# A change to a kernel

A Trainium2 kernel in raw Bass. Each change is traced through the code before it is run; then its result is given, and at the end why.

## The inputs

From the reference program:

~~~python
D_MODEL = 2048
BATCH = 1
SEQ = 256
DEPTH = 1
HEAD_DIM = 64
SWA_Q_HEADS = D_MODEL // (2 * HEAD_DIM)
SWA_KV_HEADS = max(1, SWA_Q_HEADS // 8)
SWA_GROUP = SWA_Q_HEADS // SWA_KV_HEADS
SWA_WINDOW = 128
SWA_BLOCK = 128
MOBA_HEADS = D_MODEL // (2 * HEAD_DIM)
MOBA_BLOCK = 256
MOBA_TOPK = 3
MOBA_Q_CHUNK = 32
N_HEADS = SWA_Q_HEADS + MOBA_HEADS
D_SWA = SWA_Q_HEADS * HEAD_DIM
D_SWA_KV = SWA_KV_HEADS * HEAD_DIM
D_MOBA = MOBA_HEADS * HEAD_DIM
D_MIX = D_SWA + D_MOBA
D_QKV = D_SWA + 2 * D_SWA_KV + 3 * D_MOBA
SPLIT_POINTS = [D_SWA, D_SWA + D_SWA_KV, D_SWA + 2 * D_SWA_KV,
                D_SWA + 2 * D_SWA_KV + D_MOBA, D_SWA + 2 * D_SWA_KV + 2 * D_MOBA]
REL_BUCKETS = 32
REL_MAX_DISTANCE = 2048
N_GROUPS = 4
EXPERTS_PER_GROUP = 8
N_EXPERTS = N_GROUPS * EXPERTS_PER_GROUP
D_EXPERT = 512
EXPERT_TOPK = 2
EPS = 1e-6
NEG = -1e30
SCALE = 1.0 / math.sqrt(HEAD_DIM)
kernel_name = 'hybrid_swa_sink_moba_hmoe_adaln'
_drawn_inputs = setup_inputs
def setup_inputs(seed: int = 0) -> dict:
    key = jax.random.key(seed)
    ks = jax.random.split(key, 20)
    def nrm(k, shape, scale):
        return jax.random.normal(k, shape, jnp.float32) * scale
    d = D_MODEL
    return {
        'x': nrm(ks[0], (BATCH, SEQ, d), 1.0),
        'c': nrm(ks[1], (BATCH, d), 1.0),
        'rel_bias': nrm(ks[2], (REL_BUCKETS, N_HEADS), 0.5),
        'w_ada': nrm(ks[3], (DEPTH, d, 6 * d), 0.5 * d ** -0.5),
        'b_ada': nrm(ks[4], (DEPTH, 6 * d), 0.1),
        'norm1_g': 1.0 + nrm(ks[5], (DEPTH, d), 0.02),
        'norm2_g': 1.0 + nrm(ks[6], (DEPTH, d), 0.02),
        'w_qkv': nrm(ks[7], (DEPTH, d, D_QKV), d ** -0.5),
        'attn_sinks': nrm(ks[8], (DEPTH, SWA_Q_HEADS), 0.5),
        'swa_out_g': 1.0 + nrm(ks[9], (DEPTH, D_SWA), 0.02),
        'moba_out_g': 1.0 + nrm(ks[10], (DEPTH, D_MOBA), 0.02),
        'w_o': nrm(ks[11], (DEPTH, D_MIX, d), D_MIX ** -0.5),
        'w_group': nrm(ks[12], (DEPTH, d, N_GROUPS), d ** -0.5),
        'b_group': nrm(ks[13], (DEPTH, N_GROUPS), 0.01),
        'w_expert_router': nrm(ks[14], (DEPTH, d, N_EXPERTS), d ** -0.5),
        'b_expert_router': nrm(ks[15], (DEPTH, N_EXPERTS), 0.01),
        'w_gate': nrm(ks[16], (DEPTH, N_EXPERTS, d, D_EXPERT), d ** -0.5),
        'w_up': nrm(ks[17], (DEPTH, N_EXPERTS, d, D_EXPERT), d ** -0.5),
        'w_down': nrm(ks[18], (DEPTH, N_EXPERTS, D_EXPERT, d), D_EXPERT ** -0.5),
        'final_g': 1.0 + nrm(ks[19], (d,), 0.02),
    }
def setup_inputs(seed=0):
    import zlib
    import numpy as np
    out = dict(_drawn_inputs(seed))
    spreads = {}
    factors = {'norm1_g': 6.597,
     'norm2_g': 4.979,
     'attn_sinks': 8.0,
     'swa_out_g': 8.0,
     'moba_out_g': 8.0,
     'b_group': 8.0,
     'b_expert_router': 27.238,
     'final_g': 8.372}
    for name, (base, spread) in spreads.items():
        noise = np.random.default_rng([zlib.crc32(name.encode()), seed]).standard_normal(out[name].shape)
        drawn = base * np.exp(spread * noise) if base else spread * noise
        out[name] = __import__('jax').numpy.asarray(drawn.astype(out[name].dtype))
    for name, factor in factors.items():
        out[name] = (out[name] * factor).astype(out[name].dtype)
    return out
~~~

## The kernel

This version passes the check below. Parts that the changes do not touch are left out, as marked.

~~~python
import math
from contextlib import ExitStack
import numpy as np
import concourse.bass as bass
from concourse import mybir
F32 = mybir.dt.float32
I32 = mybir.dt.int32
ALU = mybir.AluOpType
ACT = mybir.ActivationFunctionType
AX = mybir.AxisListType
P = 128
D = 2048
T = 256
H = T // P
KT = D // P
# ... lines 16 to 22 left out
G, EPG = 4, 8
E = G * EPG
FE = 512
NR = G + E
SLOTS = 64
# ... lines 28 to 30 left out
SCALE = 1.0 / math.sqrt(HD)
RING = 8
SLOT = 4096
CW = 256
# ... lines 35 to 38 left out
UL = 384
EXP_CHUNKS = 6
# ... lines 41 to 47 left out
GROUP = ([(0, k) for k in range(4)] + [(1, k) for k in range(4)] + [(0, 4), (0, 5)] + [(2, k) for k in range(4)]
         + [(1, 4), (1, 5)] + [(3, k) for k in range(4)] + [(2, 4), (2, 5), (3, 4), (3, 5)])
GU_AT = [GROUP.index((i, 0)) for i in range(4)]
DN_AT = [GROUP.index((i, 4)) for i in range(4)]
GU_END = [k + 4 for k in GU_AT]
DN_END = [k + 2 for k in DN_AT]
C_ID, C_TRI, C_ONE = 0, P, 2 * P
C_IOTA = 3 * P
C_DG = C_IOTA + SLOTS
# ... lines 57 to 68 stand in the diff
    dist = 255 - np.arange(UL)
    line = np.zeros((BUCKETS, 2 * UL), np.float32)
    line[rel_bucket(dist), np.arange(UL)] = (dist >= 0)
# ... lines 72 to 76 left out
def stream_plan():
# ... lines 78 to 89 left out
    seen, free = {}, []
# ... lines 91 to 94 left out
def layer_kernel(nc, x, c, rel_bias, w_ada, b_ada, norm1_g, norm2_g, w_qkv, attn_sinks, swa_out_g,
# ... lines 96 to 99 left out
    PE0 = sum(who == "pe" for _, _, who in order)
    assert N0 % 2 == 0
    S0 = N0 % RING
    x_v = x[0].rearrange("(h p) n -> p h n", p=P)
# ... lines 104 to 107 left out
    gate_v = w_gate[0].rearrange("e (p t) n -> e p t n", t=KT)
    up_v = w_up[0].rearrange("e (p t) n -> e p t n", t=KT)
    down_v = w_down[0].rearrange("e (k p) n -> e p k n", p=P)
    u_scr = nc.dram_tensor("u_scr", [NH, UL], F32, kind="Internal").ap()
    m_scr = nc.dram_tensor("m_scr", [6, D], F32, kind="Internal").ap()
    with ExitStack() as ctx:
        def sb(name, n, dt=F32):
            return ctx.enter_context(nc.sbuf_tensor(name, [P, n], dt))
# ... lines 116 to 143 stand in the diff
        kTa = W[:, o:o + 2 * KVA * T].rearrange("p (b t) -> p b t", t=T)
        o += 2 * KVA * T
        L = W[:, o:o + 4 * 384].rearrange("p (b t) -> p b t", b=4)
# ... lines 147 to 153 left out
        g1b = W[:, 0:D]
        wr = W[:, o - 4 * T:o - 4 * T + KT * NR].rearrange("p (t n) -> p t n", n=NR)
        lgT = W[0:NR, o - 4 * T + KT * NR:o - 4 * T + KT * NR + T]
# ... lines 157 to 169 stand in the diff
        ones = cst[:, C_ONE:C_ONE + P]
        iota = cst[:, C_IOTA:C_IOTA + SLOTS]
# ... lines 172 to 178 stand in the diff
        g1T, goT, g2T = small(KT), small(KT), small(KT)
        g1goT = sm[:, at[0] - 3 * KT:at[0] - KT]
        A1, B1, A2, B2 = small(KT), small(KT), small(KT), small(KT)
        sink = small(NHA)
# ... lines 183 to 189 stand in the diff
        assert KT * NR + T + NR <= 4 * T
        rt_at = [RT0]
        def rt(*dims):
            n = int(np.prod(dims))
            v = W[:, rt_at[0]:rt_at[0] + n]
            rt_at[0] += n
            names = "abc"[:len(dims)]
            if len(dims) == 1:
                return v
            spec = "p (" + " ".join(names) + ") -> p " + " ".join(names)
            return v.rearrange(spec, **dict(zip(names, dims)))
# ... lines 201 to 209 stand in the diff
        pe_chunk = sem("pe_chunk")
        ab_ok = sem("ab_ok")
        brow_in = sem("brow_in")
        kz = sem("kz")
        u_ps, u_ok, u_out = sem("u_ps"), sem("u_ok"), sem("u_out")
        ss_ok, ms_ok, rt_ok, id_ok = sem("ss_ok"), sem("ms_ok"), sem("rt_ok"), sem("id_ok")
        tr_ps, tr_act, tr_dve = sem("tr_ps"), sem("tr_act"), sem("tr_dve")
        aff_act, aff_dve = sem("aff_act"), sem("aff_dve")
        silu_e, silu_c = sem("silu_e"), sem("silu_c")
        accd, mod_ps, mod_ok, mod_out, mod_in = sem("accd"), sem("mod_ps"), sem("mod_ok"), sem("mod_out"), sem("mod_in")
        qkv_ok = sem("qkv_ok")
        s_ps, lg_ok, nm_ok, p_ok, sum_ok = sem("s_ps"), sem("lg_ok"), sem("nm_ok"), sem("p_ok"), sem("sum_ok")
        pn_ok, pt_ps, pt_ok, y_ps, y_ok, sq_ok, yss_ps = (sem("pn_ok"), sem("pt_ps"), sem("pt_ok"), sem("y_ps"),
                                                          sem("y_ok"), sem("sq_ok"), sem("yss_ps"))
        yms_ok, yrt_ok, yn_ok = sem("yms_ok"), sem("yrt_ok"), sem("yn_ok")
        x1_ok, x1_ss, xr_ok = sem("x1_ok"), sem("x1_ss"), sem("xr_ok")
        rw_in = sem("rw_in")
        rl_ps, rl_ok, rt_ps, pos_ps, mem_ok, ge_in, ge_ok, e2_in, e2_ok = (
            sem("rl_ps"), sem("rl_ok"), sem("rt_ps"), sem("pos_ps"), sem("mem_ok"), sem("ge_in"),
            sem("ge_ok"), sem("e2_in"), sem("e2_ok"))
        routed = sem("routed")
        eq_ok, sel_ok = sem("eq_ok"), sem("sel_ok")
# ... lines 232 to 240 stand in the diff
        v_ch, a_ch = sem("v_ch"), sem("a_ch")
        def on_ring(eng, kind, i):
            n = number[kind, i]
            eng.wait_ge(landed[n % RING], 16 * (n // RING + 1))
# ... lines 245 to 247 left out
            def link(ins):
                n[0] += 1
                ins.then_inc(s, 1)
                eng.wait_ge(s, n[0])
# ... lines 252 to 262 left out
        def quadrant_rows(pt_):
            return bass.AP(b_ada.tensor, b_ada.offset + pt_ * D, [[512, 4], [0, 32], [1, 512]])
# ... lines 265 to 278 stand in the diff
            def load(n, dst, src):
                if n >= RING:
                    who, count = free_at[n - RING]
                    read_by(sp, who, count)
                sp.dma_start(dst, src).then_inc(landed[n % RING], 16)
            for n, (kind, i, _) in enumerate(order):
                s = slot(n % RING)
                if kind in ("ada", "adv"):
                    src = ada_v[:, 2 * i[1]:2 * i[1] + 2, i[0] * D:(i[0] + 1) * D]
# ... lines 288 to 290 left out
                elif kind == "bias":
                    if i == 0:
                        sp.wait_ge(u_out, 16)
                    src = bass.AP(u_scr.tensor, u_scr.offset + i * 16 * UL, [[1, P], [UL, 16], [1, T]])
# ... lines 295 to 299 left out
            def expert_chunk(e, k, s):
                if k < 4:
                    v = (gate_v, up_v)[k % 2]
                    t0 = (k // 2) * (KT // 2)
                    return (slot(s).rearrange("p (t n) -> p t n", n=FE), v[e, :, t0:t0 + KT // 2, :])
                return (slot(s).rearrange("p (t n) -> p t n", n=D), down_v[e, :, 2 * (k - 4):2 * (k - 4) + 2, :])
            for m in range(EXP_CHUNKS * E):
                if m < RING:
                    read_by(sp, *free_at[N0 + m - RING])
                else:
                    sp.wait_ge(pe_chunk, PE0 + m - RING + 1)
# ... lines 311 to 330 stand in the diff
                sp.dma_start(out_v[:, h, n0:n0 + D // 2], acc[:, h, n0:n0 + D // 2]).then_inc(o_out, 16)
            sp.wait_ge(o_out, 16 * 2 * H)
        @block.gpsimd
        def _(pool):
            pool.dma_start(line, line_d).then_inc(line_in, 16)
            pool.dma_start(relb, rel_bias).then_inc(line_in, 16)
# ... lines 337 to 342 stand in the diff
            for i, pt_ in enumerate(MADE[2:]):
                pool.wait_ge(mod_ok, i + 2 if i else 1)
# ... lines 345 to 350 stand in the diff
                    pool.dma_start(rb[:, G:NR], bass.AP(b_router.tensor, b_router.offset, [[0, P], [1, E]])).then_inc(rw_in, 16)
                pool.dma_start(brow, quadrant_rows(pt_)).then_inc(brow_in, 16)
                pool.wait_ge(mod_ok, i + 3)
                rows = bass.AP(mrow.tensor, mrow.offset, [[mrow.ap[0][0] * 32, 4], [1, 512]])
                pool.dma_start(m_scr[pt_].rearrange("(q n) -> q n", q=4), rows).then_inc(mod_out, 16)
                pool.wait_ge(mod_out, 16 * (i + 1))
# ... lines 357 to 367 stand in the diff
            act.wait_ge(c_in, 16)
            A.activation(cE, cT, ACT.Exp, scale=-1.0).then_inc(silu_e, 1)
            act.wait_ge(x_in, 16)
# ... lines 371 to 377 stand in the diff
                act.wait_ge(tr_ps, i + 1)
                A.activation(hT[:, 2 * i:2 * i + 2, :], PS[:, i % 4, :].rearrange("p (k t) -> p k t", k=2),
                             ACT.Copy).then_inc(tr_act, 1)
# ... lines 381 to 383 left out
            for t in range(0, KT, 2):
                A.activation(hT[:, t, :], hT[:, t, :], ACT.Identity, scale=A1[:, t:t + 1],
                             bias=B1[:, t:t + 1]).then_inc(aff_act, 1)
            for cc in range(QKV_CHUNKS):
                act.wait_ge(pe_chunk, 2 * ADA_CHUNKS + cc + 1)
                ps = PS[:, cc % 4, :]
                ps2 = ps.rearrange("p (b t) -> p b t", b=2)
                if cc < NQ or BQ <= cc < BK:
                    b0 = cc * CPB if cc < NQ else NHA // 2 + (cc - BQ) * CPB
                    back = bass.AP(ps.tensor, ps.offset + P - 1, [list(ps.ap[0]), [P, 2 * CPB], [-1, P]])
                    A.activation(qT[:, b0:b0 + CPB, :].rearrange("p b (h t) -> p (b h) t", h=H), back, ACT.Copy,
                                 scale=SCALE).then_inc(qkv_ok, 1)
# ... lines 396 to 402 left out
                elif cc < BV:
                    b0 = (cc - BK) * CPB
                    for r in range(2):
                        dst = kTb[64 * r:64 * r + 64, 2 * b0 + r:2 * b0 + r + 3:2, :]
# ... lines 407 to 411 left out
            def exps(h):
                act.wait_ge(nm_ok, h + 1)
                A.activation(L[:, h % 4, 0:T], L[:, h % 4, 0:T], ACT.Exp, bias=nmx[:, h, 0:1],
                             accum_out=psum_[:, h, 0:1])
                last = A.activation(L[:, h % 4, T:384], L[:, h % 4, T:384], ACT.Exp, bias=nmx[:, h, 1:2],
                                    accum_out=psum_[:, h, 1:2])
# ... lines 418 to 425 left out
            def squares(b):
# ... lines 427 to 429 left out
                A.activation(sq[:, b % 2 * T:(b % 2 + 1) * T], yT[:, b, :], ACT.Square).then_inc(sq_ok, 1)
# ... lines 431 to 438 left out
                    squares((h - 5) // 2)
            act.wait_ge(yms_ok, 1)
# ... lines 441 to 447 stand in the diff
                    last = A.activation(sq[:, h * CW:(h + 1) * CW], x1[:, h, cc * CW:(cc + 1) * CW],
                                        ACT.Square, accum_out=part[:, h, cc:cc + 1])
# ... lines 450 to 453 left out
            A.activation(rstd, rstd, ACT.Sqrt).then_inc(rt_ok, 1)
            act.wait_ge(ab_ok, 2)
            for i in range(0, KT // 2, 2):
                act.wait_ge(tr_ps, KT // 2 + i + 1)
                for r in range(2):
                    t = 2 * i + r
                    last = A.activation(h2T[:, t, :], PS[:, i % 4, r * T:(r + 1) * T], ACT.Identity,
                                        scale=A2[:, t:t + 1], bias=B2[:, t:t + 1])
                last.then_inc(tr_act, 1)
            act.wait_ge(rl_ps, 1)
            A.activation(lgT, PS[0:NR, 4, 0:T], ACT.Copy).then_inc(rl_ok, 1)
            act.wait_ge(ge_in, 1)
# ... lines 466 to 515 stand in the diff
                A.activation(rstd[:, h:h + 1], rstd[:, h:h + 1], ACT.Sqrt).then_inc(f_r, 1)
        @block.vector
        def _(dve):
# ... lines 519 to 527 left out
            V.tensor_tensor(u_sb, PS[0:NH, 7, 0:UL], line[:, UL:2 * UL], ALU.add).then_inc(u_ok, 1)
            dve.wait_ge(ss_ok, H)
            V.tensor_scalar(rstd, ssum, 1.0 / D, EPS, ALU.mult, ALU.add).then_inc(ms_ok, 1)
# ... lines 531 to 684 left out
            by_group(R_mem, R_t8).then_inc(mem_ok, 1)
# ... lines 686 to 695 left out
            link(V.tensor_tensor(R_o1, R_o1, R_o2, ALU.add))
            link(by_group(gates, R_o1))
            dve.wait_ge(pos_ps, 1)
# ... lines 699 to 719 stand in the diff
                for k in range(2 * 4):
                    h, ch = k // 4, k % 4
                    dve.wait_ge(sc_ps, 8 * p + k + 1)
                    a = acc[:, h, 512 * ch:512 * ch + 512]
# ... lines 724 to 796 stand in the diff
                link(V.reduce_sum(ssum[:, h:h + 1], part[:, h, 0:4], axis=AX.X))
                V.tensor_scalar(rstd[:, h:h + 1], ssum[:, h:h + 1], 1.0 / D, EPS, ALU.mult, ALU.add).then_inc(f_rt, 1)
                dve.wait_ge(f_r, h + 1)
                link(V.reciprocal(rstd[:, h:h + 1], rstd[:, h:h + 1]))
                for n0 in (0, D // 2):
                    a = acc[:, h, n0:n0 + D // 2]
                    V.scalar_tensor_tensor(a, a, rstd[:, h:h + 1], fgb[:, n0:n0 + D // 2], ALU.mult, ALU.mult).then_inc(o_ok, 1)
        @block.tensor
        def _(pe):
            mm = nc.tensor.matmul
            pe.wait_ge(line_in, 32)
            mm(PS[0:NH, 7, 0:UL], relb, line[:, 0:UL], start=True, stop=True).then_inc(u_ps, 1)
            def transposes(rows, done_act, done_dve):
                for i in range(KT // 2):
                    if i >= 4:
                        pe.wait_ge(tr_act, done_act(i - 4))
                        if done_dve(i - 4):
                            pe.wait_ge(tr_dve, done_dve(i - 4))
                    for r in range(2):
                        for h in range(H):
                            last = mm(PS[:, i % 4, r * T + h * P:r * T + (h + 1) * P],
                                      rows(h, 2 * i + r), idr[:, h * P:(h + 1) * P],
                                      start=True, stop=True)
                    last.then_inc(tr_ps, 1)
            pe.wait_ge(vrow_in, 48)
            pe.wait_ge(cst_in, 16)
# ... lines 823 to 829 stand in the diff
                    pe.wait_ge(landed[j], 16 * i + 16)
                    w = slot(j).rearrange("p (t n) -> p t n", t=2)
# ... lines 832 to 835 left out
                    last.then_inc(pe_chunk, 1)
# ... lines 837 to 913 left out
            for cc in range(WO_CHUNKS):
# ... lines 915 to 923 left out
                last.then_inc(pe_chunk, 1)
# ... lines 925 to 931 left out
            last.then_inc(rl_ps, 1)
            sum_part(3)
            pe.wait_ge(rl_ok, 1)
            for h in range(H):
# ... lines 936 to 947 stand in the diff
                return s
            def scatter(p):
                pe.wait_ge(selT_ok, p + 1)
                pe.wait_ge(yd_ok, 4 * p + 4)
                for k in range(8):
                    h, ch = k // 4, k % 4
                    pe.wait_ge(acc_ok, 8 * p + max(1, k))
                    mm(PS[:, 6 + k % 2, :], selT[:, h * P:(h + 1) * P], yd[:, 512 * ch:512 * ch + 512],
                       start=True, stop=True).then_inc(sc_ps, 1)
            def sel_transpose(p, pi):
# ... lines 958 to 976 stand in the diff
                        w = ring[:, s * SLOT:(s + 2) * SLOT].rearrange("p (m t n) -> p m t n", m=2, n=FE)
                        for t in range(KT // 2):
# ... lines 979 to 985 stand in the diff
                    pe.wait_ge(hid_ok, 4 * g + i + 1)
                    for b in range(2):
                        last = nc.tensor.transpose(PS[:, 3, b * P:(b + 1) * P], hid[:, b * P:(b + 1) * P], ident)
                    last.then_inc(hd_ps, 1)
                def down(i):
# ... lines 991 to 993 left out
                    for j in range(2):
                        w = slot(chunk_at(g, DN_AT[i] + j)).rearrange("p (b n) -> p b n", b=2)
                        for b in range(2):
                            for i2 in range(2):
                                for q in range(2):
                                    ch = 2 * i2 + q
                                    last = mm(PS[64 * q:64 * q + 64, 4 + i2, :], hidT[:, b, 64 * j:64 * j + 64],
# ... lines 1001 to 1006 stand in the diff
                down(0)
# ... lines 1008 to 1014 left out
                down(2)
# ... lines 1016 to 1055 stand in the diff
def kernel(**inputs):
    import numpy as _np
# ... lines 1058 to 1073 left out
~~~

## The check

Each version is built for the chip and then run in the instruction-level simulator with its race detector on. The run must end, and the outputs must be finite and agree with the reference within bounds. A version can fail by a data race, a semaphore race, a deadlock, NaN or inf, wrong values, a read of memory that it has not written, or a refusal by the build. The simulator fills memory that was never written with NaN and refuses most reads of bytes that still belong to an earlier tile.

## Change 1, to the kernel above

~~~diff
--- before.py
+++ after.py
@@ -57,12 +57,15 @@
 C_DE = C_DG + G
 C_REV = C_DE + EPG
 C_N = C_REV + P
+PAIRS = 2 * T
+ROUNDS = T // SLOTS
 def constants():
-    c = np.zeros((P, C_N), np.float32)
+    c = np.zeros((P, C_N + PAIRS), np.float32)
     c[:, C_ID:C_ID + P] = np.eye(P)
     c[:, C_TRI:C_TRI + P] = np.triu(np.ones((P, P)), 1)
     c[:, C_ONE:C_ONE + P] = 1.0
     c[:, C_IOTA:C_IOTA + SLOTS] = np.arange(SLOTS)
+    c[:, C_N:C_N + PAIRS] = np.arange(PAIRS)
     c[:, C_DG:C_DG + G] = np.arange(G, 0, -1)
     c[:, C_DE:C_DE + EPG] = np.arange(EPG, 0, -1)
     c[:, C_REV:C_REV + P] = np.eye(P)[::-1]
@@ -116,28 +119,30 @@
         def sem(name):
             return ctx.enter_context(nc.semaphore(name))
         ring = sb("ring", RING * SLOT)
-        r1 = sb("r1", H * D)
-        r2 = sb("r2", H * D)
+        r12 = sb("r12", 2 * H * D + SLOTS)
+        r1, r2 = r12[:, 0:H * D], r12[:, H * D:2 * H * D]
         r3 = sb("r3", H * D)
         W = sb("W", 7424)
         cst = sb("cst", C_N)
         vrow = sb("vrow", P)
-        gy = sb("gy", H * CW)
+        gysq = sb("gysq", H * CW + 2 * T)
+        gy, sq = gysq[:, 0:H * CW], gysq[:, H * CW:H * CW + 2 * T]
         idr = sb("idr", H * P)
-        sq = sb("sq", 2 * T)
-        sm = sb("sm", 640)
+        sm = sb("sm", 576)
         ovi = sb("ovi", 1, I32)
+        base_i = sb("base_i", ROUNDS * E, I32)
         PS = ctx.enter_context(nc.psum_tensor("PS", [P, 8, 512], F32))
         def slot(s):
             return ring[:, s * SLOT:(s + 1) * SLOT]
-        x1 = r1[:, :].rearrange("p (h n) -> p h n", h=H)
-        qT = r1[:, :].rearrange("p (b t) -> p b t", t=T)
-        hT = r2[:, :].rearrange("p (k t) -> p k t", t=T)
+        x0 = r1.rearrange("p (h n) -> p h n", h=H)
+        qT = r1.rearrange("p (b t) -> p b t", t=T)
+        hT = r2.rearrange("p (k t) -> p k t", t=T)
         yT = hT
         kTb = r3[:, :].rearrange("p (b t) -> p b t", t=T)
-        h2T = kTb
-        acc = r3[:, :].rearrange("p (h n) -> p h n", h=H)
-        fgb = r2[:, 0:D]
+        h2T = qT
+        x1 = r3[:, :].rearrange("p (h n) -> p h n", h=H)
+        acc = x1
+        hTc = r12[:, 0:KT * PAIRS].rearrange("p (k n) -> p k n", n=PAIRS)
         VW = (KVA + NHB) * HD
         v_sb = W[:, 0:H * VW].rearrange("p (h n) -> p h n", h=H)
         o = H * VW
@@ -157,13 +162,16 @@
         RT0 = o
         yd = W[:, 0:D]
         EQ = W[:, 2048:2560].rearrange("p (h n) -> p h n", h=H)
-        selr = W[:, 2560:3072].rearrange("p (h n) -> p h n", h=H)
-        selg = W[:, 3072:3584].rearrange("p (h n) -> p h n", h=H)
-        selT = W[:, 3584:3840]
-        ex, den, rc, sg, hid = [W[:, 3840 + T * i:3840 + T * (i + 1)] for i in range(5)]
+        selg = W[:, 3584:4096].rearrange("p (h n) -> p h n", h=H)
+        selT = W[:, 4096:4352]
+        ex, hid = [W[:, 4352 + T * i:4352 + T * (i + 1)] for i in range(2)]
         hidT = W[:, 5120:5376].rearrange("p (b n) -> p b n", b=2)
         g2b = W[:, 5376:5376 + D]
         junk = W[:, 0:D]
+        hE = [v.rearrange("p (k n) -> p k n", n=SLOTS) for v in (gysq[:, :], W[:, 2560:3584])]
+        iota_pairs = W[:, 6400:6400 + PAIRS]
+        selc = W[:, 0:2 * PAIRS].rearrange("p (h n) -> p h n", h=H)
+        cntT = W[0:E, 2 * PAIRS:2 * PAIRS + P]
         ident = cst[:, C_ID:C_ID + P]
         rev = cst[:, C_REV:C_REV + P]
         tri = cst[:, C_TRI:C_TRI + P]
@@ -172,7 +180,7 @@
         at = [0]
         def small(n):
             at[0] += n
-            assert at[0] <= 640
+            assert at[0] <= 576
             return sm[:, at[0] - n:at[0]]
         ssum, rstd = small(H), small(H)
         cT, cE = small(KT), small(KT)
@@ -183,7 +191,6 @@
         nmx, psum_, rden = (small(NH * 2).rearrange("p (h t) -> p h t", t=2) for _ in range(3))
         esink = small(NHA * 2).rearrange("p (h t) -> p h t", t=2)
         part = small(H * WO_CHUNKS).rearrange("p (h c) -> p h c", h=H)
-        over = small(H * E).rearrange("p (h e) -> p h e", h=H)
         posx, gatex = (small(H * (E + 4)).rearrange("p (h e) -> p h e", h=H) for _ in range(2))
         posm, gates = posx[:, :, 0:E], gatex[:, :, 0:E]
         rb = W[:, RT0 - 4 * T + KT * NR + T:RT0 - 4 * T + KT * NR + T + NR]
@@ -201,9 +208,10 @@
         R_lg, R_goh, R_t4, R_ge, R_x = rt(H, NR), rt(H, G), rt(H, G), rt(H, G), rt(H, G, EPG)
         R_in, R_in2, R_o1, R_o2, R_t8 = (rt(H, EPG) for _ in range(5))
         R_gm, R_v1, R_v2, R_m, R_e2, R_w1 = (rt(H) for _ in range(6))
-        R_mem = rt(H, E)
-        F_h = slot(6).rearrange("p (k t) -> p k t", t=T)
-        F_ex, F_hid, F_hT, F_y = (slot(7)[:, i * FE:(i + 1) * FE] for i in range(4))
+        R_mem, R_dst = rt(H, E), rt(H, E)
+        R_d1, R_d2 = rt(H), rt(H)
+        FG = (S0 + EXP_CHUNKS * E - RING) % RING
+        fgb, sqr = slot(FG)[:, 0:D], r12[:, 0:512]
         x_in, cst_in, small_in, line_in = sem("x_in"), sem("cst_in"), sem("small_in"), sem("line_in")
         c_in, brow1_in, vrow_in, vec_ps, mc_ps, mc_ok = (sem(n) for n in ("c_in", "brow1_in", "vrow_in", "vec_ps", "mc_ps", "mc_ok"))
         landed = [sem(f"landed{s}") for s in range(RING)]
@@ -232,9 +240,9 @@
         ga_ps, hg_act, hg_dve = sem("ga_ps"), sem("hg_act"), sem("hg_dve")
         ex_ok, silu_st, hid_ok, hd_ps, hidT_ok = sem("ex_ok"), sem("silu_st"), sem("hid_ok"), sem("hd_ps"), sem("hidT_ok")
         st_ps, selT_ok, yd_ok, sc_ps, acc_ok = sem("st_ps"), sem("selT_ok"), sem("yd_ok"), sem("sc_ps"), sem("acc_ok")
-        fb_in, fb_up, fb_ex, fb_hid, fb_tps, fb_tok, fb_dn, fb_acc, fb_ht, fb_hps, fb_link = (
-            [sem(f"fb{i}") for i in range(11)])
-        fb_y = sem("fb_y")
+        cnt_ps, cnt_ok, base_ps, base_ok, gat_ok, win_ok, pairs_in, pad_ok, shift_ok = (
+            sem("cnt_ps"), sem("cnt_ok"), sem("base_ps"), sem("base_ok"), sem("gat_ok"), sem("win_ok"),
+            sem("pairs_in"), sem("pad_ok"), sem("shift_ok"))
         fg_in = sem("fg_in")
         fin_in, f_ss, f_ms, f_rt, f_r, o_ok, o_out = (sem("fin_in"), sem("f_ss"), sem("f_ms"), sem("f_rt"),
                                                     sem("f_r"), sem("o_ok"), sem("o_out"))
@@ -265,14 +273,14 @@
         @block.sync
         def _(sp):
             sp.dma_start(cT, c[0].rearrange("(p t) -> p t", t=KT)).then_inc(c_in, 16)
-            sp.dma_start(cst[:, :], cst_d).then_inc(cst_in, 16)
+            sp.dma_start(cst[:, :], cst_d[:, 0:C_N]).then_inc(cst_in, 16)
             for pt_, dst in ((SH1, brow), (SC1, sq[:, :])):
                 sp.dma_start(dst, quadrant_rows(pt_)).then_inc(brow1_in, 16)
             sp.dma_start(vrow[0:KT, :], norm1_g[0].rearrange("(t p) -> t p", p=P)).then_inc(vrow_in, 16)
             for i, v in enumerate((swa_out_g, moba_out_g)):
                 sp.dma_start(vrow[KT + i * KT // 2:KT + (i + 1) * KT // 2, :],
                              v[0].rearrange("(t p) -> t p", p=P)).then_inc(vrow_in, 16)
-            sp.dma_start(x1, x_v).then_inc(x_in, 16)
+            sp.dma_start(x0, x_v).then_inc(x_in, 16)
             def read_by(sp, who, count):
                 s, each = {"pe": (pe_chunk, 1), "dve": (accd, 2), "bias": (lg_ok, NH // 2), "x": (xr_ok, 1)}[who]
                 sp.wait_ge(s, each * count)
@@ -311,20 +319,23 @@
                 i, k = GROUP[m % 24]
                 dst, src = expert_chunk(4 * (m // 24) + i, k, (S0 + m) % RING)
                 sp.dma_start(dst, src).then_inc(landed[(S0 + m) % RING], 16)
-            sp.wait_ge(pe_chunk, PE0 + EXP_CHUNKS * E)
+            def final_gain():
+                sp.dma_start(fgb, bass.AP(final_g.tensor, final_g.offset, [[0, P], [1, D]])).then_inc(fg_in, 16)
+            sp.wait_ge(pe_chunk, PE0 + EXP_CHUNKS * E - RING + 1)
+            final_gain()
             sp.wait_ge(routed, 1)
             n_over = sp.value_load(ovi[0:1, 0:1], min_val=0, max_val=1)
             with sp.If(n_over > 0):
-                with sp.Fori(0, E) as e:
-                    sp.wait_ge(fb_dn, 8 * e + 1)
-                    for k in range(4):
-                        v = (gate_v, up_v)[k % 2]
-                        t0 = (k // 2) * (KT // 2)
-                        sp.dma_start(slot(k).rearrange("p (t n) -> p t n", n=FE),
-                                     v[e, :, t0:t0 + KT // 2, :]).then_inc(fb_in, 16)
-                    for k in range(2):
-                        sp.dma_start(slot(4 + k).rearrange("p (t n) -> p t n", n=D),
-                                     down_v[e, :, 2 * k:2 * k + 2, :]).then_inc(fb_in, 16)
+                sp.wait_ge(fg_in, 16)
+                with sp.Fori(1, ROUNDS) as r:
+                    with sp.Fori(0, E // 4) as g:
+                        for m in range(24):
+                            sp.wait_ge(pe_chunk, PE0 + EXP_CHUNKS * E * r + 24 * g + m - RING + 1)
+                            i, k = GROUP[m]
+                            dst, src = expert_chunk(bass.ds(4 * g + i, 1), k, (S0 + m) % RING)
+                            sp.dma_start(dst, src).then_inc(landed[(S0 + m) % RING], 16)
+                sp.wait_ge(pe_chunk, PE0 + ROUNDS * EXP_CHUNKS * E)
+                final_gain()
             for k in range(2 * H):
                 h, n0 = k // 2, k % 2 * (D // 2)
                 sp.wait_ge(o_ok, k + 1)
@@ -337,6 +348,7 @@
             pool.dma_start(g2T, norm2_g[0].rearrange("(p t) -> p t", t=KT)).then_inc(small_in, 16)
             pool.dma_start(sink, bass.AP(attn_sinks.tensor, attn_sinks.offset, [[0, P], [1, NHA]])).then_inc(small_in, 16)
             nc.gpsimd.memset(r3[:, :], 0.0).then_inc(kz, 1)
+            nc.gpsimd.memset(r12[:, KT * PAIRS:KT * PAIRS + SLOTS], 0.0).then_inc(pad_ok, 1)
             nc.gpsimd.memset(W[:, H * VW:H * VW + 2 * KVA * T], 0.0).then_inc(kz, 1)
             pool.wait_ge(u_ok, 1)
             pool.dma_start(u_scr, u_sb).then_inc(u_out, 16)
@@ -345,6 +357,7 @@
                 if pt_ == G2:
                     pool.wait_ge(y_ok, NH // 2)
                     pool.dma_start(g1b, bass.AP(m_scr.tensor, m_scr.offset + G1 * D, [[0, P], [1, D]])).then_inc(mod_in, 16)
+                    pool.dma_start(iota_pairs, cst_d[:, C_N:C_N + PAIRS]).then_inc(pairs_in, 16)
                     pool.dma_start(wr[:, :, 0:G], w_group[0].rearrange("(p t) n -> p t n", t=KT)).then_inc(rw_in, 16)
                     pool.dma_start(wr[:, :, G:NR], w_router[0].rearrange("(p t) n -> p t n", t=KT)).then_inc(rw_in, 16)
                     pool.dma_start(rb[:, 0:G], bass.AP(b_group.tensor, b_group.offset, [[0, P], [1, G]])).then_inc(rw_in, 16)
@@ -357,11 +370,26 @@
                 if pt_ not in (G1, G2):
                     dst = {SH2: B2, SC2: A2}[pt_]
                     pool.dma_start(dst, m_scr[pt_].rearrange("(p t) -> p t", t=KT)).then_inc(mod_in, 16)
-            pool.wait_ge(rl_ps, 1)
-            nc.gpsimd.tensor_copy(r3[:, :], r1[:, :]).then_inc(acc_ok, 1)
+            pool.wait_ge(gat_ok, H)
             pool.dma_start(g2b, bass.AP(m_scr.tensor, m_scr.offset + G2 * D, [[0, P], [1, D]])).then_inc(fin_in, 16)
-            pool.wait_ge(pe_chunk, PE0 + 24 * (E // 4 - 1) + GU_END[3])
-            pool.dma_start(fgb, bass.AP(final_g.tensor, final_g.offset, [[0, P], [1, D]])).then_inc(fg_in, 16)
+            def windows(r, g):
+                for i in range(4):
+                    first = pool.value_load(base_i[0:1, bass.ds(E * r + 4 * g + i, 1)], min_val=0, max_val=PAIRS)
+                    free = GU_END[i - 2] if i > 1 else GU_END[i + 2] - 24
+                    pool.wait_ge(pe_chunk, PE0 + EXP_CHUNKS * E * r + 24 * g + free)
+                    span = bass.AP(hTc.tensor, hTc.offset + first, [list(hTc.ap[0]), [PAIRS, KT], [1, SLOTS]])
+                    nc.gpsimd.tensor_copy(hE[i % 2], span).then_inc(win_ok, 1)
+            pool.wait_ge(pad_ok, 1)
+            pool.wait_ge(base_ok, ROUNDS)
+            pool.wait_ge(hg_act, KT // 2)
+            pool.wait_ge(hg_dve, KT // 2)
+            with pool.Fori(0, E // 4) as g:
+                windows(0, g)
+            n_over = pool.value_load(ovi[0:1, 0:1], min_val=0, max_val=1)
+            with pool.If(n_over > 0):
+                with pool.Fori(1, ROUNDS) as r:
+                    with pool.Fori(0, E // 4) as g:
+                        windows(r, g)
         @block.scalar
         def _(act):
             A = nc.scalar
@@ -371,7 +399,7 @@
             for h in range(H):
                 if h:
                     act.wait_ge(ss_ok, h)
-                A.activation(junk, x1[:, h, :], ACT.Square, accum_out=ssum[:, h:h + 1]).then_inc(ss_ok, 1)
+                A.activation(junk, x0[:, h, :], ACT.Square, accum_out=ssum[:, h:h + 1]).then_inc(ss_ok, 1)
             act.wait_ge(ms_ok, 1)
             A.activation(rstd, rstd, ACT.Sqrt).then_inc(rt_ok, 1)
             for i in range(0, KT // 2, 2):
@@ -441,7 +469,7 @@
             A.activation(sq[:, :], sq[:, :], ACT.Sqrt).then_inc(yrt_ok, 1)
             act.wait_ge(s_ps, NH)
             xs = on_ring(act, "x", 0)
-            A.activation(r1[:, :], xs, ACT.Copy).then_inc(xr_ok, 1)
+            A.activation(r3[:, :], xs, ACT.Copy).then_inc(xr_ok, 1)
             for cc in range(WO_CHUNKS):
                 act.wait_ge(x1_ok, cc + 1)
                 for h in range(H):
@@ -466,50 +494,47 @@
             A.activation(R_ge, R_ge, ACT.Exp).then_inc(ge_ok, 1)
             act.wait_ge(e2_in, 1)
             A.activation(R_e2, R_e2, ACT.Exp).then_inc(e2_ok, 1)
-            def hg_evac(g):
-                for i in range(0, KT // 2, 2):
-                    act.wait_ge(ga_ps, 8 * g + i + 1)
-                    for t in (2 * i, 2 * i + 1):
-                        last = A.activation(hT[:, t, :], PS[:, 2, t % 2 * T:(t % 2 + 1) * T], ACT.Identity,
-                                            scale=A2[:, t:t + 1], bias=B2[:, t:t + 1])
-                    last.then_inc(hg_act, 1)
+            act.wait_ge(cnt_ps, 1)
+            A.activation(cntT, PS[0:E, 6, 0:P], ACT.Copy).then_inc(cnt_ok, 1)
+            for t in range(0, KT, 2):
+                act.wait_ge(ga_ps, t + 1)
+                A.activation(hTc[:, t, :], PS[:, t % 4, :], ACT.Identity, scale=A2[:, t:t + 1],
+                             bias=B2[:, t:t + 1]).then_inc(hg_act, 1)
             def selT_evac(p):
                 act.wait_ge(st_ps, p + 1)
                 A.activation(selT, PS[:, 2, 0:T], ACT.Copy).then_inc(selT_ok, 1)
-            with act.Fori(0, E // 4) as g:
-                hg_evac(g)
+            def expert_group(q):
                 def exp_gate(i):
-                    act.wait_ge(pe_chunk, PE0 + 24 * g + GU_END[i])
+                    act.wait_ge(pe_chunk, PE0 + 24 * q + GU_END[i])
                     if i:
-                        act.wait_ge(hid_ok, 4 * g + i)
+                        act.wait_ge(hid_ok, 4 * q + i)
                     A.activation(ex, PS[:, i % 2, 0:T], ACT.Exp, scale=-1.0).then_inc(ex_ok, 1)
                 def hidT_evac(i):
-                    act.wait_ge(hd_ps, 4 * g + i + 1)
+                    act.wait_ge(hd_ps, 4 * q + i + 1)
                     A.activation(hidT, PS[:, 3, 0:T].rearrange("p (b n) -> p b n", b=2), ACT.Copy).then_inc(hidT_ok, 1)
                 exp_gate(0)
-                selT_evac(2 * g)
+                selT_evac(2 * q)
                 exp_gate(1)
                 hidT_evac(0)
                 exp_gate(2)
                 hidT_evac(1)
                 exp_gate(3)
                 hidT_evac(2)
-                selT_evac(2 * g + 1)
+                selT_evac(2 * q + 1)
                 hidT_evac(3)
+            with act.Fori(0, E // 4) as g:
+                expert_group(g)
             act.wait_ge(routed, 1)
             n_over = act.value_load(ovi[0:1, 0:1], min_val=0, max_val=1)
             with act.If(n_over > 0):
-                with act.Fori(0, E) as e:
-                    for h in range(H):
-                        act.wait_ge(fb_up, 2 * e + h + 1)
-                        A.activation(F_ex, PS[:, 0, :], ACT.Exp, scale=-1.0).then_inc(fb_ex, 1)
-                        act.wait_ge(fb_tps, 2 * e + h + 1)
-                        A.activation(F_hT, PS[:, 2, :], ACT.Copy).then_inc(fb_tok, 1)
-                act.wait_ge(fb_acc, 8 * E)
+                with act.Fori(1, ROUNDS) as r:
+                    with act.Fori(0, E // 4) as g:
+                        expert_group(E // 4 * r + g)
+                act.wait_ge(acc_ok, 4 * E * ROUNDS + 1)
             for h in range(H):
                 for ch in range(4):
                     act.wait_ge(acc_ok, 8 * (E // 2 - 1) + 4 * h + ch + 2)
-                    A.activation(F_ex, acc[:, h, 512 * ch:512 * ch + 512], ACT.Square,
+                    A.activation(sqr, acc[:, h, 512 * ch:512 * ch + 512], ACT.Square,
                                  accum_out=part[:, h, ch:ch + 1]).then_inc(f_ms, 1)
                     act.wait_ge(f_ms, 4 * h + ch + 1)
                 act.wait_ge(f_rt, h + 1)
@@ -699,21 +724,35 @@
             link(V.scalar_tensor_tensor(posm, PS[:, 7, 0:H * E].rearrange("p (h e) -> p h e", h=H), 1.0, R_mem,
                                         ALU.add, ALU.mult))
             link(V.tensor_scalar(posm, posm, -1.0, None, ALU.add))
-            link(V.scalar_tensor_tensor(over, posm, float(SLOTS), gates, ALU.is_ge, ALU.mult))
             link(V.reduce_max(R_m[:, 0:1], PS[:, 7, H * E:(H + 1) * E], axis=AX.X))
             link(V.tensor_scalar(R_m[:, 1:2], R_m[:, 0:1], float(SLOTS), None, ALU.is_gt))
             V.tensor_copy(ovi[:, :], R_m[:, 1:2]).then_inc(routed, 1)
+            dve.sem_inc(acc_ok, 1)
+            dve.wait_ge(base_ps, 1)
+            first = PS[:, 7, 3 * E:4 * E]
+            link(V.tensor_tensor(R_dst, posm, first.unsqueeze(1).to_broadcast([P, H, E]), ALU.add))
+            link(V.tensor_tensor(R_dst, R_dst, R_mem, ALU.mult))
+            link(V.reduce_max(R_d1, R_dst, axis=AX.X))
+            link(V.reduce_sum(R_d2, R_dst, axis=AX.X))
+            link(V.tensor_tensor(R_d2, R_d2, R_d1, ALU.subtract))
+            dve.wait_ge(pairs_in, 16)
+            for h in range(H):
+                link(V.tensor_scalar(selc[:, h], iota_pairs, R_d1[:, h:h + 1], None, ALU.is_equal))
+                link(V.scalar_tensor_tensor(selc[:, h], iota_pairs, R_d2[:, h:h + 1], selc[:, h], ALU.is_equal, ALU.max))
+                V.tensor_scalar(selc[:, h], selc[:, h], rstd[:, h:h + 1], None, ALU.mult).then_inc(gat_ok, 1)
+            for r in range(ROUNDS):
+                V.tensor_scalar(base_i[:, E * r:E * (r + 1)], first, float(SLOTS * r), float(PAIRS), ALU.add,
+                                ALU.min).then_inc(base_ok, 1)
             dve.wait_ge(routed, 1)
-            def build_sel(g):
+            def build_sel(g, n):
                 shape = [P, 4, SLOTS]
                 for h in range(H):
                     pos4 = posx[:, h, bass.ds(4 * g, 4)].unsqueeze(2).to_broadcast(shape)
                     V.tensor_tensor(EQ[:, h].rearrange("p (e s) -> p e s", e=4), pos4,
                                     iota.unsqueeze(1).to_broadcast(shape), ALU.is_equal).then_inc(eq_ok, 1)
-                dve.wait_ge(eq_ok, 2 * g + 2)
+                dve.wait_ge(eq_ok, 2 * n + 2)
                 for h in range(H):
                     gt4 = gatex[:, h, bass.ds(4 * g, 4)].unsqueeze(2).to_broadcast(shape)
-                    V.tensor_scalar(selr[:, h], EQ[:, h], rstd[:, h:h + 1], None, ALU.mult).then_inc(sel_ok, 1)
                     V.tensor_tensor(selg[:, h].rearrange("p (e s) -> p e s", e=4),
                                     EQ[:, h].rearrange("p (e s) -> p e s", e=4), gt4, ALU.mult).then_inc(sel_ok, 1)
             def acc_add(p):
@@ -724,73 +763,53 @@
                     V.tensor_tensor(a, a, PS[:, 6 + k % 2, :], ALU.add).then_inc(acc_ok, 1)
             def silu_up(g, i):
                 dve.wait_ge(ex_ok, 4 * g + i + 1)
-                V.tensor_scalar_add(den, ex, 1.0).then_inc(silu_st, 1)
+                V.tensor_scalar_add(ex, ex, 1.0).then_inc(silu_st, 1)
                 dve.wait_ge(silu_st, 12 * g + 3 * i + 1)
-                V.reciprocal(rc, den).then_inc(silu_st, 1)
+                V.reciprocal(ex, ex).then_inc(silu_st, 1)
                 dve.wait_ge(silu_st, 12 * g + 3 * i + 2)
-                V.tensor_tensor(sg, rc, PS[:, i % 2, 0:T], ALU.mult).then_inc(silu_st, 1)
+                V.tensor_tensor(ex, ex, PS[:, i % 2, 0:T], ALU.mult).then_inc(silu_st, 1)
                 dve.wait_ge(silu_st, 12 * g + 3 * i + 3)
                 if i:
                     dve.wait_ge(hd_ps, 4 * g + i)
-                V.tensor_tensor(hid, sg, PS[:, i % 2, T:2 * T], ALU.mult).then_inc(hid_ok, 1)
+                V.tensor_tensor(hid, ex, PS[:, i % 2, T:2 * T], ALU.mult).then_inc(hid_ok, 1)
             def result(g, i):
                 dve.wait_ge(pe_chunk, PE0 + 24 * g + DN_END[i])
-                if i == 0:
-                    dve.wait_ge(fin_in, 16)
                 ydv = yd.rearrange("p (i q n) -> p i q n", i=2, q=2)
                 g2v = g2b.rearrange("p (i q n) -> p i q n", i=2, q=2)
                 for q in range(2):
                     rows = slice(64 * q, 64 * q + 64)
                     V.tensor_tensor(ydv[64 * (i % 2):64 * (i % 2) + 64, :, q, :], PS[rows, 4:6, :],
                                     g2v[rows, :, q, :], ALU.mult).then_inc(yd_ok, 1)
-            build_sel(0)
+            build_sel(0, 0)
+            for t in range(1, KT, 2):
+                dve.wait_ge(ga_ps, t + 1)
+                V.tensor_scalar(hTc[:, t, :], PS[:, t % 4, :], A2[:, t:t + 1], B2[:, t:t + 1], ALU.mult,
+                                ALU.add).then_inc(hg_dve, 1)
+            dve.wait_ge(fin_in, 16)
+            def expert_group(g, q, n):
+                silu_up(q, 0)
+                silu_up(q, 1)
+                result(q, 0)
+                silu_up(q, 2)
+                result(q, 1)
+                acc_add(2 * q)
+                silu_up(q, 3)
+                result(q, 2)
+                dve.wait_ge(st_ps, 2 * q + 2)
+                build_sel(g + 1, n + 1)
+                result(q, 3)
+                acc_add(2 * q + 1)
             with dve.Fori(0, E // 4) as g:
-                for i in range(1, KT // 2, 2):
-                    dve.wait_ge(ga_ps, 8 * g + i + 1)
-                    for t in (2 * i, 2 * i + 1):
-                        last = V.tensor_scalar(hT[:, t, :], PS[:, 3, t % 2 * T:(t % 2 + 1) * T], A2[:, t:t + 1],
-                                               B2[:, t:t + 1], ALU.mult, ALU.add)
-                    last.then_inc(hg_dve, 1)
-                silu_up(g, 0)
-                silu_up(g, 1)
-                result(g, 0)
-                silu_up(g, 2)
-                result(g, 1)
-                acc_add(2 * g)
-                silu_up(g, 3)
-                result(g, 2)
-                dve.wait_ge(st_ps, 2 * g + 2)
-                build_sel(g + 1)
-                result(g, 3)
-                acc_add(2 * g + 1)
+                expert_group(g, g, g)
             n_over = dve.value_load(ovi[0:1, 0:1], min_val=0, max_val=1)
             with dve.If(n_over > 0):
-                for i in range(KT // 2):
-                    dve.wait_ge(fb_hps, i + 1)
-                    for r in range(2):
-                        t = 2 * i + r
-                        V.tensor_scalar(F_h[:, t, :], PS[:, 3 + i % 2, r * T:(r + 1) * T], A2[:, t:t + 1],
-                                        B2[:, t:t + 1], ALU.mult, ALU.add).then_inc(fb_ht, 1)
-                with dve.Fori(0, E) as e:
-                    for h in range(H):
-                        dve.wait_ge(fb_ex, 2 * e + h + 1)
-                        V.tensor_scalar_add(F_ex, F_ex, 1.0).then_inc(fb_link, 1)
-                        dve.wait_ge(fb_link, 6 * e + 3 * h + 1)
-                        V.reciprocal(F_ex, F_ex).then_inc(fb_link, 1)
-                        dve.wait_ge(fb_link, 6 * e + 3 * h + 2)
-                        V.tensor_tensor(F_ex, F_ex, PS[:, 0, :], ALU.mult).then_inc(fb_link, 1)
-                        dve.wait_ge(fb_link, 6 * e + 3 * h + 3)
-                        V.tensor_tensor(F_hid, F_ex, PS[:, 1, :], ALU.mult).then_inc(fb_hid, 1)
-                        for ch in range(4):
-                            dve.wait_ge(fb_dn, 8 * e + 4 * h + ch + 2)
-                            a = acc[:, h, 512 * ch:512 * ch + 512]
-                            V.tensor_tensor(F_y, PS[:, 3 + ch, :], g2b[:, 512 * ch:512 * ch + 512],
-                                            ALU.mult).then_inc(fb_y, 1)
-                            dve.wait_ge(fb_y, 8 * e + 4 * h + ch + 1)
-                            V.scalar_tensor_tensor(a, F_y, over[:, h, bass.ds(e, 1)], a,
-                                                   ALU.mult, ALU.add).then_inc(fb_acc, 1)
-                            dve.wait_ge(fb_acc, 8 * e + 4 * h + ch + 1)
-                dve.wait_ge(fb_acc, 8 * E)
+                with dve.Fori(1, ROUNDS) as r:
+                    V.tensor_scalar(posx, posx, -float(SLOTS), None, ALU.add).then_inc(shift_ok, 1)
+                    dve.wait_ge(shift_ok, r)
+                    build_sel(0, (E // 4 + 1) * r)
+                    with dve.Fori(0, E // 4) as g:
+                        expert_group(g, E // 4 * r + g, (E // 4 + 1) * r + g)
+                dve.wait_ge(fg_in, 32)
             dve.wait_ge(fg_in, 16)
             for h in range(H):
                 dve.wait_ge(f_ms, 4 * h + 4)
@@ -823,7 +842,7 @@
             mm(PS[:, 5, 0:2 * KT], vrow[0:2 * KT, :], ident[0:2 * KT, 0:2 * KT], start=True, stop=True).then_inc(vec_ps, 1)
             pe.wait_ge(id_ok, H)
             pe.wait_ge(x_in, 16)
-            transposes(lambda h, t: x1[:, h, t * P:(t + 1) * P], lambda i: (i + 2) // 2, lambda i: (i + 1) // 2)
+            transposes(lambda h, t: x0[:, h, t * P:(t + 1) * P], lambda i: (i + 2) // 2, lambda i: (i + 1) // 2)
             pe.wait_ge(silu_c, 1)
             with pe.Fori(0, 2) as i:
                 for j in range(ADA_CHUNKS):
@@ -936,12 +955,24 @@
                 last = mm(PS[:, 5, h * NR:(h + 1) * NR], lgT[:, h * P:(h + 1) * P], ident[0:NR, 0:NR], start=True, stop=True)
             last.then_inc(rt_ps, 1)
             pe.wait_ge(mem_ok, 1)
+            mm(PS[0:E, 6, 0:P], R_mem[:, 0], ones, start=True, stop=False)
+            mm(PS[0:E, 6, 0:P], R_mem[:, 1], ones, start=False, stop=True).then_inc(cnt_ps, 1)
             mm(PS[:, 7, 0:E], tri, R_mem[:, 0], start=True, stop=True)
             mm(PS[:, 7, E:2 * E], tri, R_mem[:, 1], start=True, stop=False)
             mm(PS[:, 7, E:2 * E], ones, R_mem[:, 0], start=False, stop=True)
             mm(PS[:, 7, 2 * E:3 * E], ones, R_mem[:, 0], start=True, stop=False)
             mm(PS[:, 7, 2 * E:3 * E], ones, R_mem[:, 1], start=False, stop=True).then_inc(pos_ps, 1)
-            pe.wait_ge(routed, 1)
+            pe.wait_ge(cnt_ok, 1)
+            mm(PS[:, 7, 3 * E:4 * E], cntT, tri[0:E, 0:E], start=True, stop=True).then_inc(base_ps, 1)
+            pe.wait_ge(gat_ok, H)
+            for t in range(KT):
+                if t >= 4:
+                    pe.wait_ge((hg_act, hg_dve)[t % 2], t // 2 - 1)
+                for h in range(H):
+                    last = mm(PS[:, t % 4, :], x1[:, h, t::KT], selc[:, h], start=(h == 0), stop=(h == H - 1))
+                last.then_inc(ga_ps, 1)
+            pe.wait_ge(hg_act, KT // 2)
+            pe.wait_ge(hg_dve, KT // 2)
             def chunk_at(g, m):
                 s = (S0 + m) % RING
                 pe.wait_ge(landed[s], 16 * (N0 // RING + 1 + (S0 + m) // RING) + 48 * g)
@@ -958,19 +989,9 @@
                 for h in range(H):
                     last = nc.tensor.transpose(PS[:, 2, h * P:(h + 1) * P], selg[:, h, pi * P:(pi + 1) * P], ident)
                 last.then_inc(st_ps, 1)
-            with pe.Fori(0, E // 4) as g:
-                pe.wait_ge(sel_ok, 4 * g + 4)
-                for i in range(KT // 2):
-                    if i >= 2:
-                        pe.wait_ge((hg_act, hg_dve)[i % 2], 4 * g + i // 2)
-                    for r in range(2):
-                        for h in range(H):
-                            last = mm(PS[:, 2 + i % 2, r * T:(r + 1) * T], x1[:, h, 2 * i + r::KT], selr[:, h],
-                                      start=(h == 0), stop=(h == H - 1))
-                    last.then_inc(ga_ps, 1)
-                pe.wait_ge(hg_act, 4 * g + 4)
-                pe.wait_ge(hg_dve, 4 * g + 4)
+            def expert_group(g, n):
                 def gate_up(i):
+                    pe.wait_ge(win_ok, 4 * g + i + 1)
                     for half in range(2):
                         s = chunk_at(g, GU_AT[i] + 2 * half)
                         chunk_at(g, GU_AT[i] + 2 * half + 1)
@@ -979,7 +1000,7 @@
                             k = half * (KT // 2) + t
                             for j in range(2):
                                 last = mm(PS[64 * j:64 * j + 64, i % 2, :].rearrange("p (m n) -> p m n", m=2),
-                                          hT[:, k, i * SLOTS:(i + 1) * SLOTS], w[:, :, t, 256 * j:256 * j + 256],
+                                          hE[i % 2][:, k], w[:, :, t, 256 * j:256 * j + 256],
                                           start=(k == 0), stop=(k == KT - 1))
                         last.then_inc(pe_chunk, 2)
                 def hid_transpose(i):
@@ -1001,6 +1022,7 @@
                                               w[:, b, 512 * ch:512 * ch + 512], start=(j + b == 0), stop=(j + b == 2))
                         last.then_inc(pe_chunk, 1)
                 gate_up(0)
+                pe.wait_ge(sel_ok, 2 * n + 2)
                 sel_transpose(2 * g, 0)
                 gate_up(1)
                 hid_transpose(0)
@@ -1016,40 +1038,14 @@
                 hid_transpose(3)
                 down(3)
                 scatter(2 * g + 1)
+            with pe.Fori(0, E // 4) as g:
+                expert_group(g, g)
+            pe.wait_ge(routed, 1)
             n_over = pe.value_load(ovi[0:1, 0:1], min_val=0, max_val=1)
             with pe.If(n_over > 0):
-                pe.wait_ge(acc_ok, 8 * E // 2 + 1)
-                for i in range(KT // 2):
-                    if i >= 2:
-                        pe.wait_ge(fb_ht, 2 * (i - 1))
-                    for r in range(2):
-                        for h in range(H):
-                            last = mm(PS[:, 3 + i % 2, r * T + h * P:r * T + (h + 1) * P], x1[:, h, 2 * i + r::KT],
-                                      idr[:, h * P:(h + 1) * P], start=True, stop=True)
-                    last.then_inc(fb_hps, 1)
-                pe.wait_ge(fb_ht, KT)
-                pe.sem_inc(fb_dn, 1)
-                with pe.Fori(0, E) as e:
-                    pe.wait_ge(fb_in, 96 * e + 96)
-                    for h in range(H):
-                        for m in range(2):
-                            for t in range(KT):
-                                w = slot(2 * (t // 8) + m).rearrange("p (t n) -> p t n", n=FE)
-                                last = mm(PS[:, m, :], F_h[:, t, h * P:(h + 1) * P], w[:, t % 8, :],
-                                          start=(t == 0), stop=(t == KT - 1))
-                        last.then_inc(fb_up, 1)
-                        pe.wait_ge(fb_hid, 2 * e + h + 1)
-                        for k in range(4):
-                            last = nc.tensor.transpose(PS[:, 2, k * P:(k + 1) * P], F_hid[:, k * P:(k + 1) * P], ident)
-                        last.then_inc(fb_tps, 1)
-                        pe.wait_ge(fb_tok, 2 * e + h + 1)
-                        for ch in range(4):
-                            for k in range(4):
-                                w = slot(4 + k // 2).rearrange("p (b n) -> p b n", b=2)
-                                last = mm(PS[:, 3 + ch, :], F_hT[:, k * P:(k + 1) * P],
-                                          w[:, k % 2, 512 * ch:512 * ch + 512], start=(k == 0), stop=(k == 3))
-                            last.then_inc(fb_dn, 1)
-                        pe.wait_ge(fb_acc, 8 * e + 4 * h + 4)
+                with pe.Fori(1, ROUNDS) as r:
+                    with pe.Fori(0, E // 4) as g:
+                        expert_group(E // 4 * r + g, (E // 4 + 1) * r + g)
 _INS = ['x', 'c', 'rel_bias', 'w_ada', 'b_ada', 'norm1_g', 'norm2_g', 'w_qkv', 'attn_sinks', 'swa_out_g',
         'moba_out_g', 'w_o', 'w_group', 'b_group', 'w_expert_router', 'b_expert_router', 'w_gate', 'w_up',
         'w_down', 'final_g']
~~~

### Trace

1. Hunks, in order.
 - Constants: `constants()` gains 512 columns of `np.arange(PAIRS)`; PAIRS = 512, ROUNDS = 4.
 - Buffers: `r12` (8256 words) replaces r1 and r2; `gysq` (1024) joins gy and sq; `sm` shrinks to 576; `base_i` is added. x0 is in r1, x1 = acc in r3, h2T in r1, and hTc spans r1 and r2.
 - W views: selg, selT, ex and hid move; hE, iota_pairs, selc and cntT are new.
 - `over` goes; R_dst, R_d1 and R_d2 arrive; fgb moves to ring slot FG and sqr to r12.
 - Semaphores: fb* removed; cnt, base, gat, win, pairs, pad and shift added.
 - SP: earlier gain load, and overflow rounds in place of the fallback.
 - Pool: pad memset, iota load, `windows`.
 - ACT: cntT copy, even evacuations of hTc, `expert_group`.
 - DVE: prefix offsets, selc, base_i, odd evacuations, shifted rounds.
 - PE: counts into bank 6, bases into bank 7, one gather over banks 0-3, rounds.

2. Space. Before: 32768 + 12288 + 7424 + 588 + 128 + 512 + 256 + 512 + 640 + 1 = 55117 words. After: 32768 + 8256 + 4096 + 7424 + 588 + 128 + 1024 + 256 + 576 + 1 + 128 = 55245 words, or 220980 bytes. The Trainium skill's SBUF page puts active memory at 229376 bytes per partition and usable memory near 208 KiB. The earlier version already built above the second figure at 220468, so that figure is not what bounds this allocator here. The growth of 512 bytes leaves 8396 to the active size. `sm` needs 4+32+48+64+16+192+32+16+144 = 548 ≤ 576.

3. Does x1 in r3 meet kTb? `A.activation(r3[:, :], xs, ACT.Copy)` follows `act.wait_ge(s_ps, NH)`, so all score matmuls that read kTb are done. h2T takes r1, where qT has the same last readers. Closed by that wait.

4. Does acc = x1 corrupt the gather? The gather now runs once, and PE waits `hg_act` and `hg_dve` at 8 before any expert work. Scatter adds come after that and later rounds read hTc, so x1 is not read as gather input again.

5. Gather slots: t=4 waits hg_act ≥ 1 (t=0 evacuated), t=6 waits 2, t=15 waits hg_dve ≥ 6 (t=11). ACT reads banks 0 and 2, DVE banks 1 and 3. Each output is 512 fp32, one bank. The reuse distances are right.

6. Window bounds: the largest address is 15·512 + 512 + 63 = 8255, the last word of r12, and the pad is zeroed under `pad_ok`. Columns past an expert's count hold another expert's tokens, finite, and selg gives them zero. Reuse of hE: i=0 waits PE0 + 24g − 10, the end of the previous group's gate_up(2); i=2 waits GU_END[0]. Both are the last readers.

7. Values. `cntT` holds count[e] on 32 partitions; times `tri[0:E, 0:E]` it gives the exclusive prefix sum. `R_dst` is nonzero only for members; max and sum − max give the two pair indices, also when the smaller is 0. There are 512 pairs for 256 tokens. `posx` minus 64 per round maps positions correctly, and nonmembers start at −1 and never match.

8. Counters. DVE builds 9 selections per round, so n = 9r + g matches `sel_ok` at 2n+2 and `eq_ok` at 2n+2. acc_ok ends at 1 + 4·128 = 513, what ACT awaits. Chunks per slot per group are 3, matching 48 per group. SP's wait for M = 192r + 24g + m is M − 7. FG is S0, and chunk 184 in it is covered by PE0 + 185. The counts balance.

9. W overlays: selc (0:1024) and cntT (1024:1152) sit under yd, which is written only after down matmuls. iota_pairs (6400:6912) lies inside g2b, and the g2b load waits `gat_ok` at H. What the left-out W lines place at 6400 is not shown.

10. Pool reads `ovi` without waiting `routed`. It waits `base_ok` at 4, incremented by DVE instructions after the `ovi` copy. The VectorE queue is strict FIFO. Between them several `link` waits and PE-dependent waits pass, although no link counts that copy itself. This is a weaker edge than a direct wait, and is not followed further.

11. Bank 7. PE writes counts and positions:
`mm(PS[:, 7, 2 * E:3 * E], ones, R_mem[:, 1], start=False, stop=True).then_inc(pos_ps, 1)`. Then DVE, after `dve.wait_ge(pos_ps, 1)`, reads `PS[:, 7, 0:H * E]` into posm and later `PS[:, 7, H * E:(H + 1) * E]` by `reduce_max`. Formerly PE's next line was `pe.wait_ge(routed, 1)`, which came after both reads. That line has moved to the end of the first expert loop.
 The next PE instruction is now `pe.wait_ge(cnt_ok, 1)` and then `mm(PS[:, 7, 3 * E:4 * E], cntT, tri[0:E, 0:E], ...)`. Does cnt_ok order it after the DVE reads? It is raised by ACT's copy of bank 6, which waits only `cnt_ps`, raised before pos_ps. Nothing from DVE after `mem_ok` enters that chain.

12. Columns are disjoint (96:128 against 0:96), so no value is overwritten. The bank and all four quadrants are the same. The Trainium skill's PSUM page says a TensorE write and a VectorE read on one bank × quadrant collide even on disjoint columns, and asks that semaphores guard by bank. Timing does not separate them: ACT starts the short bank-6 copy while PE runs five small matmuls, so cnt_ok can be present about when pos_ps fires. PE's base matmul then runs as DVE reads posm's input and, two linked operations later, performs reduce_max.

13. Could later DVE waits close it? `dve.wait_ge(base_ps, 1)` orders only the reads of `first`; the earlier reads lie before it in DVE order, and PE has no wait on v_ch or routed there. The later bank-7 scatter is ordered by `yd_ok`. Only the base matmul is exposed.

14. Weighing. Arithmetic, counters and buffer lifetimes hold on the printed lines. The unordered pair on bank 7 is present on every run, before any expert work, and is met first. The softer edge of step 10 comes later. The forecast is a PSUM bank conflict between the base matmul and the DVE position reads; the remaining doubt is whether the detector judges by bank rather than by bytes.

Verdict before the run: it fails with a data race (chance of passing: 30 in 100).

### Result

The version failed with a data race.

~~~text
PsumBankConflict: PSUM bank conflict (core 0): DVE READ(PS) and the earlier PE WRITE(PS) both use PSUM bank 7, partitions 0-31, and nothing orders them: the earlier instruction is PE instruction #1332 and engine DVE is only synchronized with PE instructions through #1331.
Prior Instruction I-4528 :  PE Matmult wait:S[cnt_ok]>=1 out=[dt.float32@PS_set+3680:[[4096, 128], [1, 32]]] in=[dt.float32@cst_set+128:[[588, 32], [1, 32]], dt.float32@W_set+1024:[[7424, 32], [1, 128]]] start_tensor_calc=True stop_tensor_calc=True tile_size=(32, 128) tile_position=(0, 0)  update:S[base_ps]++1
Current Instruction I-2432 : DVE TensorScalarPtr wait:S[pos_ps]>=1 out=[dt.float32@sm_set+404:[[576, 128], [36, 2], [1, 32]]] in=[dt.float32@PS_set+3584:[[4096, 128], [1, 64]], 1, dt.float32@W_set+3580:[[7424, 128], [1, 64]]] op0=AluOpType.add reverse0=False op1=AluOpType.mult reverse1=False apply_transpose=False is_tensor_scalar_addr=False is_scalar_tensor_tensor=True is_tensor_tensor_scan=False negate_second_output=False  update:S[v_ch]++1
~~~

## Trying a fix

Steps 11 to 13 found this pair: PE #1332 writes bank 7 columns 96 to 127 after `cnt_ok` alone, while DVE I-2432 reads columns 0 to 63. The base matmul must wait for `routed`, raised after both DVE reads; DVE raises it before waiting for `base_ps`.

~~~diff
--- before.py
+++ after.py
@@ -964,4 +964,5 @@
             mm(PS[:, 7, 2 * E:3 * E], ones, R_mem[:, 1], start=False, stop=True).then_inc(pos_ps, 1)
             pe.wait_ge(cnt_ok, 1)
+            pe.wait_ge(routed, 1)
             mm(PS[:, 7, 3 * E:4 * E], cntT, tri[0:E, 0:E], start=True, stop=True).then_inc(base_ps, 1)
             pe.wait_ge(gat_ok, H)
~~~

The `reduce_max` is linked before the `ovi` copy that raises `routed`, so both bank-7 reads precede the base matmul. No cycle forms, and no count or space changes. The chain `routed`, `base_ps`, `base_ok` also orders the `ovi` copy before Pool's load, closing step 10. What remains is a later fault that the first one hid: the overlay at 6400 beside left-out W lines, the windows with a register offset, or the overflow rounds. Chance of passing: 77 in 100.

The patched version passed the check.

The pass confirms that the wait on `routed` cures the fault; the patched version was not run on a chip. The base matmul no longer overlaps the compare and the `ovi` copy. Bank 6, free after `cnt_ok`, was another place, not tried. "closing step 10" is false: Pool's `ovi` load was already ordered through `windows(0, g)`, `pe_chunk` and `sel_ok`. No second fault appeared.

## Why change 1 failed

The deciding rule is that two engines' accesses to one PSUM bank × quadrant must be ordered by a wait; it is on the Trainium skill's PSUM page. In the earlier kernel `pe.wait_ge(routed, 1)` stood right after the position matmuls. The change moved it past the first expert loop and put the base matmul, behind `cnt_ok` alone, where it had stood. If the accesses overlap on a chip, the page reports `PSUM_COLLISION` and mostly wrong read data.

The trace in hindsight. Steps 11 to 13 decided it. Step 10 is false in "This is a weaker edge than a direct wait": Pool reads `ovi` after `windows(0, g)`, whose last wait is `PE0 + 176`. PE reaches that count only past its `sel_ok` wait, and `build_sel` raises `sel_ok` after `dve.wait_ge(routed, 1)`, so the copy was already ordered; the patched version keeps that read. Step 12's remark that `cnt_ok` can be present about when `pos_ps` fires is a timing guess, and the message does not need it. Step 9 left one overlay at 6400 to unseen lines, and the passing run reported nothing there. The build reached simulation, so the buffers fit.

To carry over. When a change moves a wait such as `pe.wait_ge(routed, 1)` later and adds a matmul where it stood, check by PSUM bank × quadrant, not by column, that every other engine's earlier reads and writes there are ordered before the matmul through some wait.
